# A change to a kernel

A Trainium2 kernel in raw Bass. Each change is traced through the code before it is run; then its result is given, and at the end why.

## The inputs

From the reference program:

~~~python
D_MODEL = 1024
BATCH = 1
SEQ = 512
DEPTH = 2
F32 = jnp.float32
N_MIXERS = 4
N_META = 16
EXPAND = 2
D_INNER = EXPAND * D_MODEL
RMS_EPS = 1e-6
LN_EPS = 1e-5
ROPE_THETA = 10000.0
Q_BLOCK = 128
HY_SHORT = 3
HY_EMB = 33
HY_BANDS = (HY_EMB - 1) // 2
HY_HIDDEN = 64
HY_SHORT_DECAY_PCT = 0.3
HY_LONG_DECAY_PCT = 1.5
HY_DECAY_TARGET = 1e-2
HY_FILTER_EPS = 1e-6
DA_HEAD_DIM = 64
DA_V_DIM = 2 * DA_HEAD_DIM
DA_HEADS = D_INNER // DA_V_DIM
DA_QK = DA_HEADS * 2 * DA_HEAD_DIM
DA_NORM_EPS = 1e-5
GDN_HEAD_DIM = 128
GDN_V_HEADS = D_INNER // GDN_HEAD_DIM
GDN_K_HEADS = GDN_V_HEADS // 2
GDN_QK = GDN_K_HEADS * GDN_HEAD_DIM
GDN_SHORT = 3
GDN_CHUNK = 64
CF_WIDTH = 31
N_A = (DEPTH + 3) // N_MIXERS
N_B = (DEPTH + 2) // N_MIXERS
N_C = (DEPTH + 1) // N_MIXERS
N_D = DEPTH // N_MIXERS
DEPTH_2 = 1
HEAD_DIM = 64
NEG_INF = -1e30
Q_BLOCK_2 = 64
A_HEADS = 8
IDX_HEADS = 8
IDX_DIM = 32
DSA_TOPK_MAX = 256
B_HEADS = 8
B_KV_HEADS = 2
B_GROUP = B_HEADS // B_KV_HEADS
CMP_LEN = 32
def setup_inputs(seed=0):
    out = dict(first_inputs(seed))
    for name, value in second_inputs(seed + 1).items():
        if name != "x":
            out[name + "_2"] = value
    return out
def setup_inputs(seed=0):
    import zlib
    import numpy as np
    out = dict(_drawn_inputs(seed))
    spreads = {}
    factors = {'hy_f_b1': 8.0,
     'hy_f_b2': 6.544,
     'hy_f_b3': 5.294,
     'hy_f_freq': 6.596,
     'da_subln': 3.635,
     'norm_mix_2': 4.785,
     'pe_k_2': 8.0,
     'w1_k_2': 2.672,
     'w2_k_2': 2.895,
     'pe_v_2': 3.696,
     'norm_ffn_2': 2.826,
     'b_group_2': 5.207,
     'b_expert_2': 6.355,
     'norm_final_2': 2.825}
    for name, (base, spread) in spreads.items():
        noise = np.random.default_rng([zlib.crc32(name.encode()), seed]).standard_normal(out[name].shape)
        drawn = base * np.exp(spread * noise) if base else spread * noise
        out[name] = jnp.asarray(drawn.astype(out[name].dtype))
    for name, factor in factors.items():
        out[name] = (out[name] * factor).astype(out[name].dtype)
    return out
~~~

## The kernel

This version passes the check below. Parts that the changes do not touch are left out, as marked.

~~~python
import math
import numpy as np
import concourse.bass as bass
from concourse import mybir
from contextlib import ExitStack
F32 = mybir.dt.float32
F32R = mybir.dt.float32r
I32 = mybir.dt.int32
U32 = mybir.dt.uint32
ALU = mybir.AluOpType
ACT = mybir.ActivationFunctionType
AX = mybir.AxisListType
T = 528
L = 512
NM = 16
D = 1024
# ... lines 17 to 24 left out
LAM_INIT = 0.8 - 0.6 * math.exp(-0.3)
# ... lines 26 to 30 left out
        self.handles, self.counts, self.table = {}, {}, {}
    def mark(self, name, *event):
        return self.step(name, event, 1)
    def land(self, name, *event):
        return self.step(name, event, 16)
    def step(self, name, event, by):
        self.counts[name] = self.counts.get(name, 0) + by
        self.table[name, event] = self.counts[name]
# ... lines 39 to 46 left out
    def wait_ge(self, name, *event):
        self.until(name, self.signals.reached(name, event))
    def own(self, name):
        self.until(name, self.signals.counts.get(name, 0))
# ... lines 51 to 55 left out
    def then_inc(self, handle, by):
        return self
# ... lines 58 to 63 left out
def mm3(e, out, l, r, start, stop):
    e.matmul(out, lhsT=l[0], rhs=r[0], start=start, stop=False)
    e.matmul(out, lhsT=l[0], rhs=r[1], start=False, stop=False)
    return e.matmul(out, lhsT=l[1], rhs=r[0], start=False, stop=stop)
def hi_part(e, hi, src, scale=1.0):
    return e.activation(hi, src, ACT.Copy, bias=0.0, scale=scale)
def lo_part(e, lo, src, hi):
    return e.tensor_tensor(lo, src, hi.bitcast(F32), ALU.subtract)
def act(e, out, in_, func, bias=0.0, scale=1.0, accum=None):
    return e.activation(out, in_, func, bias=bias, scale=scale, accum_out=accum)
def ts(e, out, a, s1, s2, op0, op1=None):
    if op1 is None:
        return e.tensor_scalar(out, a, s1, None, op0)
    return e.tensor_scalar(out, a, s1, s2, op0, op1)
def halves(x):
    return x.rearrange("p (a b) -> p a b", a=2)
# ... lines 80 to 86 left out
def build(nc, stack, I, C, out):
    S = Signals()
    mark, land = S.mark, S.land
    def sb(name, shape, dt, at):
        return nc.alloc_sbuf_tensor_at(name, shape, dt, offset=at, align_bytes=16)
    def wk(w, cols):
        return w.rearrange("(k p) c -> p k c", p=128)[:, :, cols[0]:cols[1]]
    chunks, first = [], {}
    def plan(name, *aps):
        first[name] = len(chunks)
# ... lines 97 to 163 left out
    NR, NS = 3, 2
# ... lines 165 to 174 left out
    def lo_by(i):
        pool = i in even_slots if i >= EX else i % 3 == 0
        return ("w.lo.pool", i) if pool and not gathered(i) else ("w.lo.vec", i)
    def raw_of(i):
        k, c, _ = chunks[i]
        x = raw[i % NR] if i < EX else ex_raw[(i - EX) % ER]
        return x[:, 0:k * c]
    def landing(i):
# ... lines 183 to 191 stand in the diff
    def each_chunk(engine, last):
        while upcoming[engine] <= min(last, len(chunks) - 1):
            upcoming[engine] += 1
            yield upcoming[engine] - 1
    def raw_free(w, i):
        if i >= EX + ER:
            w.wait_ge(*lo_by(i - ER))
        elif i >= EX + NR:
            mix_over(w)
        elif i >= NR:
            w.wait_ge(*lo_by(i - NR))
    def sync_weights(e, w, last):
        for i in each_chunk("sync", last):
            if gathered(i):
                continue
            raw_free(w, i)
            k, c, pieces = chunks[i]
            dst = raw_of(i).rearrange("p (k c) -> p k c", k=k)
            for where, src in pieces:
                e.dma_start(where(dst), src).then_inc(*land(landing(i), i))
# ... lines 212 to 220 left out
    def scalar_weights(e, w, last):
        for i in each_chunk("scalar", last):
            w.wait_ge(landing(i), i)
            if i >= EX + ES:
                w.wait_ge("w.done", i - ES)
            elif i == EX + 3:
# ... lines 227 to 234 stand in the diff
            if lo_by(i)[0] == f"w.lo.{engine}":
                w.wait_ge("w.hi", i)
                hi, lo = split_of(i)
                lo_part(e, lo, raw_of(i), hi).then_inc(*mark(*lo_by(i)))
    at = RING + 8192 * 7
    HN = at
    hn_h, hn_l = (sb(n, [128, 8, T], F32R, HN + 16896 * i) for i, n in enumerate(("hn_h", "hn_l")))
    at += 2 * 16896
    HT = at
    hT = sb("hT", [128, 8, T], F32, at)
    at += 16896
    ident = sb("ident", [128, 128], F32, at)
    ones = sb("ones", [128, 128], F32, at + 512)
    identr = sb("identr", [128, 128], F32R, at + 1024)
    VECN = 400
    vec = sb("vec", [128, VECN], F32, at + 1536)
    at = (at + 1536 + 4 * VECN + 24 + 31) // 32 * 32
    SQ = at
    sq = [sb(f"sq{i}", [128, T], F32, at + 2112 * i) for i in range(2)]
    at += 4224
    FREE = at
    ps = stack.enter_context(nc.psum_tensor("ps", [128, 8, 512], F32))
    bank = [ps[:, i, :] for i in range(8)]
    pairs = [ps[:, 2 * i:2 * i + 2, :] for i in range(4)]
    eps6, eps5 = vec[:, 396:397], vec[:, 397:398]
# ... lines 260 to 266 left out
    col, V, VPLACE = 0, {}, []
# ... lines 268 to 270 left out
        V[name] = vec[:, col:col + n]
# ... lines 272 to 321 left out
            e.tensor_copy(vec[:, 128 * b:128 * b + n], bank[b][:, 0:n]).then_inc(*mark("in.vec", "vec", b))
# ... lines 323 to 330 left out
    def scalar_rstd(e, w, x, src, n, width, eps, r, banks, ready):
        for k in range(width):
            ready(w, k)
            if k >= 2:
                w.wait_ge(f"{x}.pe", "sq", k - 2)
            act(e, sq[k % 2][:, 0:n], src(k), ACT.Square).then_inc(*mark(f"{x}.act", "sq", k))
        w.wait_ge("in.pool", "eps")
        w.wait_ge(f"{x}.pe", "sq", width - 1)
        half = n // 2 if n > 512 else n
        for i in range(n // half):
            act(e, r[:, half * i:half * i + half], banks[i][:, 0:half], ACT.Sqrt, bias=eps,
                scale=1.0 / (128 * width)).then_inc(*mark(f"{x}.act", "sqrt"))
    def tensor_rstd(e, w, x, n, width, banks):
        half = n // 2 if n > 512 else n
        w.wait_ge("in.pool", "ones")
        for k in range(width):
            w.wait_ge(f"{x}.act", "sq", k)
            for i in range(n // half):
                t = e.matmul(banks[i][:, 0:half], lhsT=ones[:], rhs=sq[k % 2][:, half * i:half * i + half],
                             start=(k == 0), stop=(k == width - 1))
            t.then_inc(*mark(f"{x}.pe", "sq", k))
    def vector_rstd(e, w, x, r):
        w.wait_ge(f"{x}.act", "sqrt")
        e.reciprocal(r, r).then_inc(*mark(f"{x}.vec", "r"))
        w.wait_ge(f"{x}.vec", "r")
    def scalar_norm(e, w, x, n, tmp):
        for k in range(8):
            w.wait_ge(f"{x}.vec", "scaled", k)
            hi_part(e, hn_h[:, k, 0:n], tmp[k % 2][:, 0:n]).then_inc(*mark(f"{x}.act", "hi", k))
    def vector_norm(e, w, x, src, g, n, tmp, r):
        for k in range(8):
            if k >= 2:
                w.wait_ge(f"{x}.act", "hi", k - 2)
                normed(w, x, k - 2)
            e.scalar_tensor_tensor(tmp[k % 2][:, 0:n], src(k), g[:, k:k + 1], r[:, 0:n], ALU.mult,
                                   ALU.mult).then_inc(*mark(f"{x}.vec", "scaled", k))
            if k % 2:
                w.wait_ge(f"{x}.act", "hi", k)
                lo_part(e, hn_l[:, k, 0:n], tmp[1][:, 0:n], hn_h[:, k, 0:n]).then_inc(*mark(f"{x}.vec", "lo", k))
    def gpsimd_norm(e, w, x, n, tmp):
        for k in range(0, 8, 2):
            w.wait_ge(f"{x}.act", "hi", k)
            lo_part(e, hn_l[:, k, 0:n], tmp[0][:, 0:n], hn_h[:, k, 0:n]).then_inc(*mark(f"{x}.pool", "lo", k))
    def normed(w, x, k):
        w.wait_ge(f"{x}.vec" if k % 2 else f"{x}.pool", "lo", k)
    def vector_post(e, w, x, y, g, n, r):
        for k in range(8):
            e.scalar_tensor_tensor(y[:, k, :], y[:, k, :], g[:, k:k + 1], r[:, 0:n], ALU.mult,
                                   ALU.mult).then_inc(*mark(f"{x}.vec", "scaled", k))
            if k % 2 == 0:
                w.wait_ge(f"{x}.vec", "scaled", k)
                e.tensor_tensor(hT[:, k, T - n:T], hT[:, k, T - n:T], y[:, k, :], ALU.add).then_inc(*mark(f"{x}.vec", "h", k))
    def gpsimd_post(e, w, x, y, n):
        for k in range(1, 8, 2):
            w.wait_ge(f"{x}.vec", "scaled", k)
            e.tensor_tensor(hT[:, k, T - n:T], hT[:, k, T - n:T], y[:, k, :], ALU.add).then_inc(*mark(f"{x}.pool", "h", k))
    def added(w, x, k):
        w.wait_ge(f"{x}.pool" if k % 2 else f"{x}.vec", "h", k)
    PH = FREE
# ... lines 390 to 446 left out
    def tensor_hyena(e, w):
        w.wait_ge("n0.act", "sqrt")
        for kind, x, step in HY:
            pr = pairs[step % 4]
            pair_free(w, step)
            if kind == "net":
                src = zT if x == 0 else hid0
# ... lines 454 to 462 left out
            wh, wl = parts(n)
# ... lines 464 to 480 left out
    def scalar_hyena(e, w):
        last = first["hyo", 0] - 1
        for kind, x, step in HY:
# ... lines 484 to 491 left out
            src = pr[:, :, 0:264]
# ... lines 493 to 499 left out
            if s < 3:
# ... lines 501 to 506 left out
                act(e, halves(cc[:]), src, ACT.Identity, bias=mb[:, q:q + 1],
                    scale=V["conv_w1"][:, q:q + 1]).then_inc(*mark("hy.act", "evicted", x))
# ... lines 509 to 517 left out
            e.scalar_tensor_tensor(x, y, -c, x, ALU.mult, ALU.add).then_inc(*mark("vec"))
# ... lines 519 to 525 left out
        for kind, x, step in HY:
# ... lines 527 to 543 left out
                e.scalar_tensor_tensor(cc[:], th[h][:], 1.0, cc[:], ALU.add, ALU.mult).then_inc(*mark("hy.vec", "silu", x))
                w.wait_ge("hy.vec", "silu", x)
                e.scalar_tensor_tensor(gg[:, c, :], gg[:, c, :], 0.5, cc[:], ALU.mult, ALU.mult).then_inc(*mark("hy.vec", "done", x))
# ... lines 547 to 560 left out
        for kind, x, step in HY:
# ... lines 562 to 590 left out
    at = RING
# ... lines 592 to 598 left out
    at = HN + 24576
# ... lines 600 to 610 left out
    yh = sb("yh", [128, 16, T], F32R, PH)
    yl = sb("yl", [128, 16, T], F32R, PH + 33792)
# ... lines 613 to 688 left out
            e.tensor_tensor(fsum[0:n, i, z, :], hp[0:n, m, 0:256], hp[0:n, m, 256:512], op).then_inc(*mark("cv.vec", "sum", c, i))
# ... lines 690 to 703 left out
                e.tensor_tensor(fsum[0:n, i, z, :], hp[0:n, m, 0:256], hp[0:n, m, 256:512], op).then_inc(*mark("cv.pool", "sum", c, i))
# ... lines 705 to 802 left out
    def vector_freq(e, w, c, z):
# ... lines 804 to 812 left out
        H, X = hcs[z % 2][0:fn, :], b0[0:fn, :]
# ... lines 814 to 967 left out
    def conv_over(w):
        w.wait_ge("cv.pe", "back", 7, 1)
# ... lines 970 to 972 left out
    def tensor_out(e, w, x, xh, xl, width, ready):
        half = width // 2
        for m in range(8):
            n = first[x, m]
            wh, wl = parts(n)
            pr = pairs[m % 4]
            if m >= 4:
                w.wait_ge(f"{x}.act", "evicted", m - 4)
            w.wait_ge(*lo_by(n))
            for i in range(2):
                for k in range(16):
                    ready(w, k)
                    t = mm3(e, pr[:, i, 0:half], (wh[:, k, :], wl[:, k, :]),
                            (xh[:, k, half * i:half * i + half], xl[:, k, half * i:half * i + half]), k == 0, k == 15)
            t.then_inc(*mark("w.done", n))
    def scalar_out(e, w, x, y, width, m, last):
        n = first[x, m]
        scalar_weights(e, w, min(n + 1, last))
        w.wait_ge("w.done", n)
# ... lines 992 to 1030 stand in the diff
    for i in range(2):
        qk_h.append(sb(f"qk_h{i}", [128, L + T], F32R, at))
        qk_l.append(sb(f"qk_l{i}", [128, L + T], F32R, at + 4160))
        vt_h.append(sb(f"vt_h{i}", [128, 5, 128], F32R, at + 8320))
        vt_l.append(sb(f"vt_l{i}", [128, 5, 128], F32R, at + 10880))
        zb.append(sb(f"zb{i}", [128, L], F32, at + 13440))
        at += 15488
    pT_h = sb("pT_h", [128, 4, L], F32R, at)
    pT_l = sb("pT_l", [128, 4, L], F32R, at + 8192)
    pM_h = sb("pM_h", [16, L], F32R, at + 16384)
# ... lines 1041 to 1066 stand in the diff
                DA.append(("pv", h - 1))
            if h < 15:
                DA.append(("unit", h + 1, i, 0))
            if i:
                DA.append(("turn_p", h, i - 1))
            elif h:
                DA.append(("turn_p", h - 1, 3))
            if i == 2 and h:
                DA.append(("mean_sq", h - 1))
# ... lines 1076 to 1084 stand in the diff
                DA.append(("turn_v", h + 1))
            if i in (1, 2) and h < 15:
                DA.append(("rotated", h + 1, i - 1))
    DA += [("turn_p", 15, 3), ("pv", 15), ("mean_sq", 15)]
    da_turn = {x: n for n, x in enumerate(x for x in DA if x[0] in ("turn_v", "turn_p", "normal"))}
    da_turn_at = list(da_turn)
    def unit_free(w, h, s, i):
        if h or s:
            h, s = (h, s - 1) if s else (h - 1, 3)
            w.wait_ge("da.vec" if s == 3 else "da.act", "unit", h, s, i)
    def turn_free(w, x):
        if da_turn[x]:
            was, *of = da_turn_at[da_turn[x] - 1]
            w.wait_ge("da.vec", {"turn_v": "v", "turn_p": "pT", "normal": "normal"}[was], *of)
    def unit_at(s, i):
        width = L if s in (0, 3) else T
# ... lines 1101 to 1111 stand in the diff
            s, i = of
            sync_weights(e, w, min(first["da", h, s] + 3, first["dao", 0] - 1))
            if s < 2 and i == 1:
                width = unit_at(s, i)[0]
                w.wait_ge("da.act", "unit", h, s, 1)
                if h:
# ... lines 1118 to 1131 stand in the diff
                width, half, a = unit_at(s, i)
                p = pbank[i]
# ... lines 1134 to 1140 stand in the diff
                else:
# ... lines 1142 to 1153 stand in the diff
            elif kind == "scores":
                i, = of
                w.wait_ge("da.vec", "qk", h, 0)
                w.wait_ge("da.vec", "qk", h, 1)
# ... lines 1158 to 1169 left out
            elif kind == "turn_p":
# ... lines 1171 to 1182 left out
                e.transpose(mbank[0:16, c], p[:, 0:16], ident[:]).then_inc(*mark("da.pe", "p16", h, i))
            elif kind == "pv":
# ... lines 1185 to 1187 left out
                w.wait_ge("da.vec", "v16", h)
# ... lines 1189 to 1193 left out
            elif kind == "mean_sq":
                w.wait_ge("da.act", "sq", h)
# ... lines 1196 to 1201 left out
    def tensor_normal(e, w, h, b):
        w.wait_ge("da.vec", "rms", h // 4)
        for j in range(4):
            t = e.matmul(b[:, 128 * j:128 * j + 128], lhsT=ms[:, 4 * h + j:4 * h + j + 1].broadcast_to([128, 128]), rhs=ident[:], start=True, stop=True)
        t.then_inc(*mark("da.pe", "normal", h))
    def vector_normal(e, w, h, b):
# ... lines 1208 to 1232 stand in the diff
                if s < 2:
                    if h:
                        w.wait_ge("da.vec", "qk", h - 1, s)
                    act(e, QR[s][:, sl], src, ACT.Copy, scale=0.125 if s == 0 else 1.0).then_inc(*mark("da.act", "unit", h, s, i))
                elif s == 2:
                    if h:
                        w.wait_ge("da.pe", "v16", h - 1)
# ... lines 1240 to 1248 stand in the diff
                d = slice(0, L) if s == 0 else slice(L, L + T)
                w.wait_ge("da.vec", "turned", h, s)
                if h >= 2:
                    w.wait_ge("da.pe", "scores", h - 2, 3, 1)
# ... lines 1253 to 1266 stand in the diff
                mx, ls = stat[:, z:z + 2], stat[:, z + 2:z + 4]
                p = [p0[i % 2], p1[i % 2]]
                for m in range(2):
                    w.wait_ge("da.vec", "max", h, i, m)
                    act(e, halves(p[m][:]), sc[m][:, :, 0:264], ACT.Exp, bias=mx[:, m:m + 1],
                        accum=ls[:, m:m + 1]).then_inc(*mark("da.act", "exp", h, i, m))
            elif kind == "weigh":
# ... lines 1274 to 1276 left out
                w.wait_ge("da.vec", "lam1", h, i)
                act(e, p[1][:], p[1][:], ACT.Copy, scale=ls[:, 1:2]).then_inc(*mark("da.act", "p1", h, i))
            elif kind == "turn_p":
# ... lines 1280 to 1284 left out
                hi_part(e, pT_h[:, :, c], tbank.rearrange("p (j q) -> p j q", j=4)).then_inc(*mark("da.act", "pT", h, i))
                if i == 3:
                    w.wait_ge("da.pe", "p16", h, 3)
                    hi_part(e, pM_h[:], mbank[0:16, :]).then_inc(*mark("da.act", "pM", h))
            elif kind == "pv":
                w.wait_ge("da.pe", "pv", h)
                act(e, og[:, h, :], mbank, ACT.Copy).then_inc(*mark("da.act", "og", h))
                if h >= 2:
                    w.wait_ge("da.pe", "ms", h - 2)
                act(e, sq[b][:, 0:L], mbank, ACT.Square).then_inc(*mark("da.act", "sq", h))
            elif kind == "mean_sq" and h % 4 == 3:
                c = ms[:, 4 * h - 12:4 * h + 4]
# ... lines 1297 to 1316 stand in the diff
                s, i = of
                n = first["da", h, s]
# ... lines 1319 to 1327 stand in the diff
                d = slice(0, L) if s == 0 else slice(L, L + T)
                w.wait_ge("da.pool", "rope", h, s)
                e.tensor_tensor(QR[s][:, 0:width], QR[s][:, 0:width], QS[s][:, 0:width], ALU.add).then_inc(*mark("da.vec", "turned", h, s))
                w.wait_ge("da.act", "qk", h, s)
# ... lines 1332 to 1341 stand in the diff
                mx, ls = stat[:, z:z + 2], stat[:, z + 2:z + 4]
                p = [p0[i % 2], p1[i % 2]]
                if h or i >= 2:
                    w.wait_ge("da.pe", "p16", *((h, i - 2) if i >= 2 else (h - 1, i + 2)))
                for m in range(2):
                    w.wait_ge("da.pe", "scores", h, i, m)
                    e.tensor_reduce(mx[:, m:m + 1], sc[m][:, :, 0:264], AX.XY, ALU.max, negate=True).then_inc(*mark("da.vec", "max", h, i, m))
            elif kind == "weigh":
# ... lines 1350 to 1353 left out
                e.reciprocal(ls, ls).then_inc(*mark("da.vec", "rsum", h, i))
                w.wait_ge("da.vec", "rsum", h, i)
                e.tensor_tensor(ls[:, 1:2], ls[:, 1:2], stat[:, 2:3], ALU.mult).then_inc(*mark("da.vec", "lam1", h, i))
                w.wait_ge("da.act", "p1", h, i)
                e.scalar_tensor_tensor(p[0][:], p[0][:], ls[:, 0:1], p[1][:], ALU.mult, ALU.add).then_inc(*mark("da.vec", "p", h, i))
            elif kind == "turn_p":
# ... lines 1360 to 1362 left out
                lo_part(e, pT_l[:, :, c], tbank.rearrange("p (j q) -> p j q", j=4), pT_h[:, :, c]).then_inc(*mark("da.vec", "pT", h, i))
                if i == 3:
                    w.wait_ge("da.act", "pM", h)
# ... lines 1366 to 1372 stand in the diff
                e.tensor_copy(ms[:, 4 * h:4 * h + 4], mbank[:, 384:388]).then_inc(*mark("da.vec", "ms", h))
                if h % 4 == 3:
                    c = ms[:, 4 * h - 12:4 * h + 4]
                    w.wait_ge("da.act", "rms", h // 4)
                    e.reciprocal(c, c).then_inc(*mark("da.vec", "rms", h // 4))
# ... lines 1378 to 1385 stand in the diff
                lo_weights(e, w, "pool", min(first["da", h, s] + 1, first["dao", 0] - 1))
# ... lines 1387 to 1393 stand in the diff
    def da_over(w):
        w.wait_ge("da.vec", "og", 15)
        w.wait_ge("da.act", "sq", 15)
        w.wait_ge("da.vec", "ms", 15)
        w.wait_ge("w.done", first["dao", 0] - 1)
        w.wait_ge("da.pe", "ms", 15)
        w.wait_ge("da.pool", "rope", 15, 1)
# ... lines 1401 to 1411 left out
    def og_split(w, h):
        w.wait_ge("dao.pool" if h % 2 else "dao.vec", "lo", h)
# ... lines 1414 to 1459 left out
                e.tensor_copy(pf[:], pi[:]).then_inc(*mark("vec"))
# ... lines 1461 to 1498 left out
    at = A + 24576
# ... lines 1500 to 1509 left out
    at = A + 29184
    R = [sb(f"R{i}", [128, L], F32, at + 2048 * i) for i in range(2)]
    X = [sb(f"X{i}", [128, L], F32, at + 4096 + 2048 * i) for i in range(2)]
# ... lines 1513 to 1518 left out
    at = B
# ... lines 1520 to 1534 left out
    at = B
# ... lines 1536 to 1542 left out
    PT = {"a": ((A + 37376, A + 41472), (A, A + 4096), (B + 22528, B + 26624), (B + 30720, B + 47104)),
          "b": ((A + 37376, A + 41472), (A + 16384, A + 20480), (B, B + 4096), (B + 8192, B + 12288))}
    PT = {z: [[sb(f"pt_{z}{k}{x}", [128, 4, 256], F32R, o) for x, o in zip("hl", at_)] for k, at_ in enumerate(PT[z])] for z in "ab"}
# ... lines 1546 to 1558 left out
    ROT = {0: (ka_h[:], ka_l[:], 0, 1.0, None), 1: (qi_h[:, 0, :], qi_l[:, 0, :], 2, 1.0, None),
# ... lines 1560 to 1573 left out
    def tensor_project(e, w, x):
        name, c, rot, over = PX[x]
        n = first[name]
        wh, wl = parts(n)
# ... lines 1578 to 1590 left out
    def scalar_project(e, w, x):
# ... lines 1592 to 1597 left out
        elif x in (9, 10):
            act(e, craw[x - 9][:, 0:L], b, ACT.Copy).then_inc(*mark("px.act", "left", x))
        elif x in values_at:
            w.wait_ge("cp.vec", "vc")
            act(e, vraw[x][:], b, ACT.Copy).then_inc(*mark("px.act", "left", x))
        else:
            hi, lo, tab, scale, plain = ROT[rot]
# ... lines 1605 to 1645 left out
    def vector_project(e, w, x):
        rot = PX[x][2]
        lo_weights(e, w, "vec", first[PX[x][0]] + 1)
        if rot is not None and ROT[rot][4]:
            hi, lo = ROT[rot][4]
            w.wait_ge("px.act", "plain", rot)
            lo_part(e, lo, R[rot % 2][:], hi).then_inc(*mark("px.vec", "plain", rot))
    def vector_rotated(e, w, rot):
        hi, lo = ROT[rot][0:2]
        r, s = R[rot % 2], X[rot % 2]
        w.wait_ge("px.pool", rot)
        e.tensor_tensor(r[:], r[:], s[:], ALU.add).then_inc(*mark("px.vec", "rotated", rot))
# ... lines 1658 to 1827 left out
    def half(r):
# ... lines 1829 to 1840 left out
    def place_of(n, r):
        z, i, a = PAIRS[n]
        c = slice(128 * (n % 2), 128 * (n % 2) + 128)
        hi, lo = PT["a" if z == "a" else "b"][2 * (n // 2 % 2) + r]
# ... lines 1845 to 1849 left out
    def tensor_gate(e, w, n):
        for x in pieces_of(n):
            z, g, j, p = PIECES[x]
            c = first["gate", z, g]
            wh, wl = parts(c)
# ... lines 1855 to 1979 left out
    def scalar_turn(e, w, n):
        for r in range(2):
            hi, lo, src = place_of(n, r)
# ... lines 1983 to 1994 left out
    def vector_turn(e, w, n):
        for r in range(2):
            hi, lo, src = place_of(n, r)
            w.wait_ge("at.act", "hi", n, r)
            lo_part(e, lo, src, hi).then_inc(*mark("at.vec", "lo", n, r))
    def tensor_compressed_out(e, w, c, a):
# ... lines 2001 to 2007 left out
        hi, lo = cT(i)
# ... lines 2009 to 2012 left out
    def tensor_product(e, w, c):
        z, i, a = PAIRS[2 * c]
        for r in range(2):
# ... lines 2016 to 2019 left out
            hi, lo = PT["a" if z == "a" else "b"][2 * (c % 2) + r]
# ... lines 2021 to 2092 left out
    at = B + 32768
# ... lines 2094 to 2096 left out
    at = A + 38400
# ... lines 2098 to 2165 left out
        wh, wl = parts(n)
# ... lines 2167 to 2259 left out
            e.tensor_reduce(l, cx[:], AX.X, ALU.add).then_inc(*mark("ns.vec", "sum", i))
# ... lines 2261 to 2461 left out
    at = A
# ... lines 2463 to 2474 left out
    before = sb("before", [128, 32, 32], F32, at + 8192)
# ... lines 2476 to 2758 left out
        e.scalar_tensor_tensor(s, s, 1.0, b[:, 0:256], ALU.add, ALU.mult).then_inc(*mark("mo.vec", "silu", n))
# ... lines 2760 to 2781 left out
        wh, wl = parts(c)
# ... lines 2783 to 2886 left out
            e.tensor_tensor(acc[:, j, :], acc[:, j, :], f[:, 0, :], ALU.add).then_inc(*mark("fin.vec", "sum", j))
# ... lines 2888 to 2995 left out
    lo, hi = math.log(1e-2) / 1.5, math.log(1e-2) / 0.3
# ... lines 2997 to 3049 left out
    arrays, I, C = {}, {}, {}
# ... lines 3051 to 3053 left out
        I[name] = nc.dram_tensor("in_" + name, a.shape, mybir.dt.from_np(a.dtype), kind="ExternalInput").ap()
# ... lines 3055 to 3057 left out
        C[name] = nc.dram_tensor("c_" + name, a.shape, mybir.dt.from_np(a.dtype), kind="ExternalInput").ap()
# ... lines 3059 to 3062 left out
~~~

## The check

Each version is built for the chip and then run in the instruction-level simulator with its race detector on. The run must end, and the outputs must be finite and agree with the reference within bounds. A version can fail by a data race, a semaphore race, a deadlock, NaN or inf, wrong values, a read of memory that it has not written, or a refusal by the build. The simulator fills memory that was never written with NaN and refuses most reads of bytes that still belong to an earlier tile. The race detector takes semaphore waits and drains, with what follows from them, as order. Queue order serves between TensorE's matmuls and transposes, except in the row-tile case below; on another engine it does not order a compute instruction's write after an earlier compute instruction's read, whatever the distance. It also counts as data races, when nothing orders them, two engines on one PSUM bank and 32-partition quadrant, reads included; two matmuls from different row tiles of one tiling mode into one bank and quadrant; and two Pool instructions in which different Q7 cores both read or both write the same 16 partitions, the cores being counted from each operand's start partition. A wait on an engine's compute instruction covers its earlier compute instructions. Most reads of SBUF or PSUM bytes last written under another tensor's name are refused, padding included.

## Change 1, to the kernel above

~~~diff
--- before.py
+++ after.py
@@ -183,9 +183,13 @@
         if i < EX:
             return f"w.raw{i % NR}"
         return f"w.gather{(i - EX) % ER}" if gathered(i) else f"w.expert{(i - EX) % ER}"
+    ASIDE = (first["da", 0, 1], first["da", 0, 2])
+    aside = []
     def split_of(i):
         k, c, _ = chunks[i]
         x = (whi[i % NS], wlo[i % NS]) if i < EX else (ex_hi[(i - EX) % ES], ex_lo[(i - EX) % ES])
+        if i in ASIDE:
+            x = aside[ASIDE.index(i)]
         return [y[:, 0:k * c] for y in x]
     def parts(i):
         return [y.rearrange("p (k c) -> p k c", k=chunks[i][0]) for y in split_of(i)]
@@ -227,8 +231,8 @@
                 w.wait_ge("ro.pe", "acc", 3, 1)
             elif i == EX + 2:
                 w.wait_ge("hnd")
-            elif i >= NS:
-                w.wait_ge("w.done", i - NS)
+            elif i >= NS and i not in ASIDE:
+                w.wait_ge("w.done", i - NS if i - NS not in ASIDE else i - 2 * NS)
             hi_part(e, split_of(i)[0], raw_of(i)).then_inc(*mark("w.hi", i))
     def lo_weights(e, w, engine, last):
         for i in each_chunk(engine, last):
@@ -992,39 +996,135 @@
         act(e, halves(y[:, m, :]), pairs[m % 4][:, :, 0:width // 2], ACT.Copy).then_inc(*mark(f"{x}.act", "evicted", m))
     oT = sb("oT", [128, 8, T], F32, HN)
     r1 = sb("r1", [128, T], F32, HN + 16896)
+    HALF = ((0, 272), (272, T))
+    BLOCKS = ((0, 16), (16, 144), (144, 272), (272, 400), (400, T))
+    BLOCKS_OF = ((0, 1, 2), (3, 4))
+    A = FREE
+    r1 = sb("r1", [128, T], F32, A + 84224)
+    lamv = sb("lamv", [128, 4, 64], F32, A + 88448)
+    stat = sb("stat", [128, 64], F32, A + 89472)
+    rt1, rt2 = stat[:, 24:29], stat[:, 32:37]
+    aside += [[sb(f"aside{i}{x}", [128, 1024], F32R, A + 67584 + 8192 * i + 4096 * j) for j, x in enumerate("hl")] for i in range(2)]
+    def tensor_sums(e, w, at, k, blocks, begin, end):
+        for j in blocks:
+            a = BLOCKS[j][0]
+            t = e.matmul(bank[6][:, at + j:at + j + 1], lhsT=sq[k % 2][:, a:a + 128], rhs=ones[:, 0:1],
+                         start=(begin and j == blocks[0]), stop=(end and j == blocks[-1]))
+        return t
+    def tensor_spread(e, w, r, z):
+        for j in BLOCKS_OF[z]:
+            a, b = BLOCKS[j]
+            t = e.matmul(bank[7 - z][:, a - HALF[z][0]:b - HALF[z][0]], lhsT=r[:, j:j + 1].broadcast_to([128, 128]),
+                         rhs=ident[:, 0:b - a], start=True, stop=True)
+        return t
+    def out_pair(m):
+        return pairs[m % 3][:, :, 0:264]
     def sync_hyo(e, w):
         conv_over(w)
         w.wait_ge("cv.vec", "fl", 7, 2)
         e.dma_start(hT[:].rearrange("p k t -> p (k t)"), hkeep).then_inc(*land("keep", "back"))
-        sync_weights(e, w, first["hyo", 7] + 3)
+        e.dma_start(lamv[:].rearrange("p a b -> p (a b)"),
+                    I["da_lambda"].rearrange("a b c -> a (b c)")[0, :].partition_broadcast(128)).then_inc(*land("lamv"))
+        sync_weights(e, w, first["da", 0, 1])
+        w.wait_ge(*lo_by(first["hyo", 5]))
+        w.wait_ge(*lo_by(first["hyo", 7]))
+        e.dma_start(cs_t[:], C["rope"][0]).then_inc(*land("rope"))
+        e.dma_start(sn_t[:], C["rope"][1]).then_inc(*land("rope"))
+        sync_weights(e, w, first["da", 0, 2])
     def tensor_hyo(e, w):
         conv_over(w)
-        tensor_out(e, w, "hyo", yh, yl, T, lambda w, k: w.wait_ge("cv.pool", "y", k // 2, k % 2))
-        w.wait_ge("hyo.act", "evicted", 7)
-        tensor_rstd(e, w, "p0", T, 8, bank[6:8])
+        w.wait_ge("in.pool", "ones")
+        for m in range(8):
+            n = first["hyo", m]
+            wh, wl = parts(n)
+            if m >= 3:
+                w.wait_ge("hyo.vec", "evicted", m - 3)
+            w.wait_ge(*lo_by(n))
+            for i in range(2):
+                c = slice(264 * i, 264 * i + 264)
+                for k in range(16):
+                    w.wait_ge("cv.pool", "y", k // 2, k % 2)
+                    t = mm3(e, out_pair(m)[:, i], (wh[:, k, :], wl[:, k, :]), (yh[:, k, c], yl[:, k, c]), k == 0, k == 15)
+            t.then_inc(*mark("w.done", n))
+            if m:
+                w.wait_ge("hyo.act", "sq", m - 1)
+                tensor_sums(e, w, 304, m - 1, range(5), m == 1, False).then_inc(*mark("hyo.pe", "sum", m - 1))
+        w.wait_ge("hyo.act", "sq", 7)
+        tensor_sums(e, w, 304, 7, range(5), False, True).then_inc(*mark("hyo.pe", "sum", 7))
+        w.wait_ge("hyo.vec", "r")
+        for z in range(2):
+            tensor_spread(e, w, rt1, z).then_inc(*mark("hyo.pe", "r", z))
     def scalar_hyo(e, w):
         conv_over(w)
         for m in range(8):
-            scalar_out(e, w, "hyo", oT, T, m, len(chunks))
-        scalar_rstd(e, w, "p0", lambda k: oT[:, k, :], T, 8, eps6, r1, bank[6:8], lambda w, k: w.own("hyo.act"))
+            n = first["hyo", m]
+            scalar_weights(e, w, n + 1 if m < 7 else first["da", 0, 2])
+            if m == 2:
+                w.wait_ge("hyo.vec", "lam0")
+                act(e, stat[:, 0:2], stat[:, 0:2], ACT.Exp).then_inc(*mark("hyo.act", "lam"))
+            if m == 6:
+                w.wait_ge("in.pool", "eps")
+                act(e, stat[:, 40:41], eps6, ACT.Sqrt).then_inc(*mark("hyo.act", "table"))
+            w.wait_ge("w.done", n)
+            if m >= 2:
+                w.wait_ge("hyo.pe", "sum", m - 2)
+            act(e, halves(sq[m % 2][:, 0:T]), out_pair(m), ACT.Square).then_inc(*mark("hyo.act", "sq", m))
+        w.wait_ge("hyo.pe", "sum", 7)
+        act(e, rt1, bank[6][:, 304:309], ACT.Sqrt, bias=eps6, scale=1.0 / D).then_inc(*mark("hyo.act", "sqrt"))
+        w.wait_ge("hyo.pe", "r", 1)
+        act(e, r1[:, 272:T], bank[6][:, 0:256], ACT.Copy).then_inc(*mark("hyo.act", "r"))
     def vector_hyo(e, w):
         conv_over(w)
         for m in range(8):
-            lo_weights(e, w, "vec", first["hyo", m] + 1)
-        vector_rstd(e, w, "p0", r1[:])
-        w.wait_ge("keep", "back")
-        vector_post(e, w, "p0", oT, V["post0"], T, r1)
+            lo_weights(e, w, "vec", first["hyo", m] + 1 if m < 7 else first["da", 0, 2])
+            if m == 2:
+                w.wait_ge("lamv")
+                e.tensor_tensor(lamv[:, 0, :], lamv[:, 0, :], lamv[:, 1, :], ALU.mult).then_inc(*mark("hyo.vec", "lamv"))
+                e.tensor_tensor(lamv[:, 2, :], lamv[:, 2, :], lamv[:, 3, :], ALU.mult).then_inc(*mark("hyo.vec", "lamv"))
+                w.wait_ge("hyo.vec", "lamv")
+                e.tensor_reduce(stat[:, 0:2], lamv[:, 0:4:2, :], AX.X, ALU.add).then_inc(*mark("hyo.vec", "lam0"))
+            if m == 3:
+                w.wait_ge("hyo.act", "lam")
+                e.tensor_tensor(stat[:, 2:3], stat[:, 1:2], stat[:, 0:1], ALU.subtract).then_inc(*mark("hyo.vec", "lam"))
+                w.wait_ge("hyo.vec", "lam")
+                ts(e, stat[:, 2:3], stat[:, 2:3], -LAM_INIT, None, ALU.add).then_inc(*mark("hyo.vec", "lam1"))
+                ts(e, stat[:, 3:4], V["subln"], 0.5 * (1.0 - LAM_INIT), None, ALU.mult).then_inc(*mark("hyo.vec", "lam1"))
+            w.wait_ge("hyo.act", "sq", m)
+            ts(e, halves(oT[:, m, :]), out_pair(m), V["post0"][:, m:m + 1], None, ALU.mult).then_inc(*mark("hyo.vec", "evicted", m))
+        w.wait_ge("hyo.act", "sqrt")
+        e.reciprocal(rt1, rt1).then_inc(*mark("hyo.vec", "r"))
     def gpsimd_hyo(e, w):
         conv_over(w)
         for m in range(8):
-            lo_weights(e, w, "pool", first["hyo", m] + 1)
-        w.wait_ge("keep", "back")
-        gpsimd_post(e, w, "p0", oT, T)
-    def hyo_over(w):
-        w.wait_ge("w.done", first["hyo", 7])
-        w.wait_ge("p0.vec", "h", 6)
-        w.wait_ge("p0.pool", "h", 7)
-    A = FREE
+            lo_weights(e, w, "pool", first["hyo", m] + 1 if m < 7 else first["da", 0, 2])
+    def vector_step(e, w, z):
+        c = slice(*HALF[z])
+        r = r1[:, c] if z else bank[7][:, 0:272]
+        def low(k):
+            w.wait_ge("n1.act", "hi", z, k)
+            e.scalar_tensor_tensor(hn_l[:, k, c], hT[:, k, c], V["pre1"][:, k:k + 1], hn_h[:, k, c].bitcast(F32), ALU.mult,
+                                   ALU.subtract).then_inc(*mark("n1.vec", "lo", z, k))
+        w.wait_ge("hyo.pe", "r", z)
+        if z:
+            w.wait_ge("hyo.act", "r")
+        for k in range(8):
+            w.wait_ge("hyo.vec", "evicted", k)
+            e.tensor_tensor(oT[:, k, c], oT[:, k, c], r, ALU.mult).then_inc(*mark("n1.vec", "scaled", z, k))
+            w.wait_ge("n1.vec", "scaled", z, k)
+            w.wait_ge("keep", "back")
+            e.tensor_tensor(hT[:, k, c], hT[:, k, c], oT[:, k, c], ALU.add).then_inc(*mark("n1.vec", "h", z, k))
+            if k:
+                low(k - 1)
+        low(7)
+    def scalar_step(e, w, z, k):
+        c = slice(*HALF[z])
+        w.wait_ge("n1.vec", "h", z, k)
+        hi_part(e, hn_h[:, k, c], hT[:, k, c], V["pre1"][:, k:k + 1]).then_inc(*mark("n1.act", "hi", z, k))
+        if k >= 2:
+            w.wait_ge("n1.pe", "sum", z, k - 2)
+        else:
+            w.wait_ge("hyo.pe", "sum", 6 + k)
+        act(e, sq[k % 2][:, c], hT[:, k, c], ACT.Square).then_inc(*mark("n1.act", "sq", z, k))
     og = sb("og", [128, 16, L], F32, A)
     at = A + 32768
     qk_h, qk_l, vt_h, vt_l, zb = [], [], [], [], []
@@ -1041,26 +1141,21 @@
     pM_l = sb("pM_l", [16, L], F32R, at + 18432)
     at += 20480
     p0 = [sb(f"p0{i}", [128, T], F32, at + 2112 * i) for i in range(2)]
-    lamv = sb("lamv", [128, 4, 64], F32, at + 4224)
-    stat = sb("stat", [128, 64], F32, at + 4224 + 1024)
     ms = sb("ms", [128, 64], F32, at + 5504 + 4224)
     qr1, qs1 = (sb(n, [128, T], F32, at + 5504 + 2112 * i) for i, n in enumerate(("qr1", "qs1")))
     at += 5504 + 4224 + 256
+    rrb = sb("rrb", [128, T], F32, at)
+    tz = sb("tz", [128, 256], F32, at + 2112)
+    at += 2112 + 1024
     assert at <= TOP
     spare = [RING + 8192 * i + 4096 for i in range(7)]
     cs_t, sn_t, qr0, qs0, p1a, p1b, ov = (sb(f"sp{i}", [128, T], F32, s) for i, s in enumerate(spare))
     p1 = [p1a, p1b]
-    rr = sb("rr", [128, T], F32, A)
-    dtmp = [sb(f"dtmp{i}", [128, T], F32, A + 2112 * (i + 1)) for i in range(2)]
     sc = [ps[:, 2 + 2 * m:4 + 2 * m, :] for m in range(2)]
     tbank, mbank, pbank = bank[6], bank[7], [bank[0], bank[1]]
     QR, QS = (qr0, qr1), (qs0, qs1)
-    DA = []
-    for s in range(4):
-        DA += [("unit", 0, s, 0), ("unit", 0, s, 1)]
-        if s in (1, 2):
-            DA.append(("rotated", 0, s - 1))
-    DA += [("v16", 0), ("turn_v", 0)]
+    DA = [("unit", 0, s, i) for s in range(3) for i in range(2)]
+    DA += [("unit", 0, 3, 0), ("silu", 0, 0), ("unit", 0, 3, 1), ("v16", 0), ("turn_v", 0), ("rotated", 0, 0), ("silu", 0, 1), ("rotated", 0, 1)]
     for h in range(16):
         for i in range(4):
             if i == 1 and h:
@@ -1076,9 +1171,13 @@
             if i == 3 and h < 15:
                 DA.append(("v16", h + 1))
             DA.append(("scores", h, i))
+            if i == 3 and h < 15:
+                DA.append(("silu", h + 1, 0))
             if h < 15:
                 DA.append(("unit", h + 1, i, 1))
             DA.append(("weigh", h, i))
+            if i == 3 and h < 15:
+                DA.append(("silu", h + 1, 1))
             if i == 2 and h > 4:
                 DA.append(("normal", h - 5))
             if i == 3 and h < 15:
@@ -1101,11 +1200,6 @@
         half = width // 2
         return width, half, T - width + half * i
     def sync_da(e, w):
-        hyo_over(w)
-        e.dma_start(cs_t[:], C["rope"][0]).then_inc(*land("rope"))
-        e.dma_start(sn_t[:], C["rope"][1]).then_inc(*land("rope"))
-        e.dma_start(lamv[:].rearrange("p a b -> p (a b)"),
-                    I["da_lambda"].rearrange("a b c -> a (b c)")[0, :].partition_broadcast(128)).then_inc(*land("rope"))
         for kind, h, *of in DA:
             if kind != "unit":
                 continue
@@ -1118,14 +1212,37 @@
                     w.wait_ge("da.vec", "turned", h - 1, s)
                 for j in range(4):
                     e.dma_start(QS[s][32 * j:32 * j + 32, 0:width], QR[s][32 * (j ^ 1):32 * (j ^ 1) + 32, 0:width]).then_inc(*land(f"swap{s}", h))
+    def first_bank(s, i):
+        return bank[(2, 4, 0)[s] + i]
+    def tensor_first(e, w, s, i, k):
+        n = first["da", 0, s]
+        wh, wl = parts(n)
+        width, half, a = unit_at(s, i)
+        w.wait_ge(*lo_by(n))
+        w.wait_ge("n1.vec", "lo", i, k)
+        t = mm3(e, first_bank(s, i)[:, 0:half], (wh[:, k, :], wl[:, k, :]), (hn_h[:, k, a:a + half], hn_l[:, k, a:a + half]), k == 0, k == 7)
+        if k == 7:
+            t.then_inc(*(mark("w.done", n) if i else mark("da.pe", "unit", 0, s)))
+    def tensor_first_head(e, w):
+        w.wait_ge("hyo.vec", "evicted", 7)
+        w.wait_ge("hyo.act", "r")
+        for z in range(2):
+            for k in range(8):
+                w.wait_ge("n1.act", "sq", z, k)
+                tensor_sums(e, w, 304, k, BLOCKS_OF[z], k == 0 and z == 0, k == 7 and z == 1).then_inc(*mark("n1.pe", "sum", z, k))
+                for s in range(2 if z else 3):
+                    tensor_first(e, w, s, z, k)
+        for k in range(8):
+            tensor_first(e, w, 2, 1, k)
+        w.wait_ge("n1.vec", "r")
+        for z in range(2):
+            tensor_spread(e, w, rt2, z).then_inc(*mark("n1.pe", "r", z))
     def tensor_da(e, w):
-        hyo_over(w)
-        tensor_rstd(e, w, "n1", T, 8, bank[6:8])
-        w.wait_ge("n1.act", "sqrt")
+        tensor_first_head(e, w)
         for x in DA:
             kind, h, *of = x
             b = h % 2
-            if kind == "unit":
+            if kind == "unit" and (h or of[0] == 3):
                 s, i = of
                 n = first["da", h, s]
                 wh, wl = parts(n)
@@ -1134,7 +1251,7 @@
                 w.wait_ge(*lo_by(n))
                 unit_free(w, h, s, i)
                 for k in range(8):
-                    normed(w, "n1", k)
+                    w.wait_ge("n1.vec", "lo", 1, k)
                     t = mm3(e, p[:, 0:half], (wh[:, k, :], wl[:, k, :]), (hn_h[:, k, a:a + half], hn_l[:, k, a:a + half]), k == 0, k == 7)
                 if i:
                     t.then_inc(*mark("w.done", n))
@@ -1142,12 +1259,15 @@
                     t.then_inc(*mark("da.pe", "unit", h, s))
             elif kind == "v16":
                 w.wait_ge("da.act", "unit", h, 2, 1)
+                w.wait_ge("n1.act", "r", 0)
                 if h >= 2:
                     w.wait_ge("da.vec", "ms", h - 2)
                 e.transpose(mbank[0:16, 384:512], ov[:, 0:16], ident[:]).then_inc(*mark("da.pe", "v16", h))
             elif kind == "turn_v":
                 w.wait_ge("da.act", "unit", h, 2, 1)
                 turn_free(w, x)
+                w.wait_ge("n1.act", "r", 0)
+                w.wait_ge("n1.act", "r", 1)
                 for j in range(4):
                     t = e.transpose(tbank[:, 128 * j:128 * j + 128], ov[:, 16 + 128 * j:144 + 128 * j], ident[:])
                 t.then_inc(*mark("da.pe", "v", h))
@@ -1208,25 +1328,45 @@
         w.wait_ge("da.pe", "normal", h)
         w.wait_ge("da.vec", "og", h)
         e.tensor_tensor(og[:, h, :], og[:, h, :], b, ALU.mult).then_inc(*mark("da.vec", "normal", h))
+    def scalar_first(e, w, s, i):
+        width, half, a = unit_at(s, i)
+        sl = slice(half * i, half * i + half)
+        if i:
+            w.wait_ge("w.done", first["da", 0, s])
+        else:
+            w.wait_ge("da.pe", "unit", 0, s)
+        act(e, (QR[0], QR[1], ov)[s][:, sl], first_bank(s, i)[:, 0:half], ACT.Copy,
+            scale=0.125 if s == 0 else 1.0).then_inc(*mark("da.act", "unit", 0, s, i))
+    def scalar_first_head(e, w):
+        for z in range(2):
+            for k in range(8):
+                scalar_step(e, w, z, k)
+                if z and 2 <= k < 5:
+                    scalar_first(e, w, k - 2, 0)
+            if z == 0:
+                scalar_weights(e, w, first["da", 0, 3])
+        w.wait_ge("n1.pe", "sum", 1, 7)
+        act(e, rt2, bank[6][:, 304:309], ACT.Sqrt, bias=eps6, scale=1.0 / D).then_inc(*mark("n1.act", "sqrt"))
+        for s in range(3):
+            scalar_first(e, w, s, 1)
+        for z in range(2):
+            a, b = HALF[z]
+            w.wait_ge("n1.pe", "r", z)
+            act(e, rrb[:, a:b], bank[7 - z][:, 0:b - a], ACT.Copy).then_inc(*mark("n1.act", "r", z))
     def scalar_da(e, w):
-        hyo_over(w)
-        w.wait_ge("da.vec", "lam0")
-        act(e, stat[:, 0:2], stat[:, 0:2], ACT.Exp).then_inc(*mark("da.act", "lam"))
-        scalar_rstd(e, w, "n1", lambda k: hT[:, k, :], T, 8, eps6, rr, bank[6:8], lambda w, k: added(w, "p0", k))
-        scalar_norm(e, w, "n1", T, dtmp)
-        w.own("n1.act")
-        w.wait_ge("n1.vec", "lo", 7)
-        w.wait_ge("n1.pool", "lo", 6)
+        scalar_first_head(e, w)
         for kind, h, *of in DA:
             b = h % 2
-            if kind == "unit":
+            if kind == "unit" and (h or of[0] == 3):
                 s, i = of
                 n = first["da", h, s]
                 width, half, a = unit_at(s, i)
                 sl = slice(half * i, half * i + half)
                 src = pbank[i][:, 0:half]
                 scalar_weights(e, w, min(n + 1, first["dao", 0] - 1))
-                if i:
+                if s == 3:
+                    w.wait_ge("da.vec", "unit", h, s, i)
+                elif i:
                     w.wait_ge("w.done", n)
                 else:
                     w.wait_ge("da.pe", "unit", h, s)
@@ -1240,9 +1380,9 @@
                         w.wait_ge("da.pe", "v", h - 1)
                     act(e, ov[:, sl], src, ACT.Copy).then_inc(*mark("da.act", "unit", h, s, i))
                 else:
-                    if h >= 2:
-                        w.wait_ge("da.vec", "og", h - 2)
-                    act(e, zb[b][:, sl], src, ACT.Tanh, scale=0.5).then_inc(*mark("da.act", "unit", h, s, i))
+                    if h or i:
+                        w.wait_ge("da.vec", "silu", *((h, 0) if i else (h - 1, 1)))
+                    act(e, tz[:], zb[b][:, sl], ACT.Tanh, scale=0.5).then_inc(*mark("da.act", "unit", h, s, i))
             elif kind == "rotated":
                 s, = of
                 width = L if s == 0 else T
@@ -1253,14 +1393,17 @@
                 hi_part(e, qk_h[b][:, d], QR[s][:, 0:width]).then_inc(*mark("da.act", "qk", h, s))
             elif kind == "turn_v":
                 w.wait_ge("da.pe", "v", h)
+                w.wait_ge("n1.vec", "r")
                 if h >= 2:
                     w.wait_ge("da.pe", "pv", h - 2)
-                hi_part(e, vt_h[b][:, 0:4, :], tbank.rearrange("p (j d) -> p j d", j=4)).then_inc(*mark("da.act", "v", h))
+                for j in range(4):
+                    hi_part(e, vt_h[b][:, j, :], tbank[:, 128 * j:128 * j + 128], rt2[:, j + 1:j + 2]).then_inc(*mark("da.act", "v", h))
             elif kind == "v16":
                 w.wait_ge("da.pe", "v16", h)
+                w.wait_ge("n1.vec", "r")
                 if h >= 2:
                     w.wait_ge("da.pe", "pv", h - 2)
-                hi_part(e, vt_h[b][0:16, 4, :], mbank[0:16, 384:512]).then_inc(*mark("da.act", "v16", h))
+                hi_part(e, vt_h[b][0:16, 4, :], mbank[0:16, 384:512], rt2[0:16, 0:1]).then_inc(*mark("da.act", "v16", h))
             elif kind == "scores":
                 i, = of
                 z = 8 + 8 * (i % 2)
@@ -1297,20 +1440,16 @@
                 w.wait_ge("da.vec", "ms", h)
                 act(e, c, c, ACT.Sqrt, bias=eps5, scale=1.0 / 128).then_inc(*mark("da.act", "rms", h // 4))
     def vector_da(e, w):
-        hyo_over(w)
+        for z in range(2):
+            vector_step(e, w, z)
+        w.wait_ge("n1.act", "sqrt")
+        e.reciprocal(rt2, rt2).then_inc(*mark("n1.vec", "r"))
+        lo_weights(e, w, "vec", first["da", 0, 3])
         w.wait_ge("rope")
-        e.tensor_tensor(lamv[:, 0, :], lamv[:, 0, :], lamv[:, 1, :], ALU.mult).then_inc(*mark("da.vec", "lamv"))
-        e.tensor_tensor(lamv[:, 2, :], lamv[:, 2, :], lamv[:, 3, :], ALU.mult).then_inc(*mark("da.vec", "lamv"))
-        w.own("da.vec")
-        e.tensor_reduce(stat[:, 0:2], lamv[:, 0:4:2, :], AX.X, ALU.add).then_inc(*mark("da.vec", "lam0"))
-        w.wait_ge("da.act", "lam")
-        e.tensor_tensor(stat[:, 2:3], stat[:, 1:2], stat[:, 0:1], ALU.subtract).then_inc(*mark("da.vec", "lam"))
-        w.own("da.vec")
-        ts(e, stat[:, 2:3], stat[:, 2:3], -LAM_INIT, None, ALU.add).then_inc(*mark("da.vec", "lam"))
-        ts(e, stat[:, 3:4], V["subln"], 0.5 * (1.0 - LAM_INIT), None, ALU.mult).then_inc(*mark("da.vec", "lam"))
-        vector_rstd(e, w, "n1", rr[:])
-        vector_norm(e, w, "n1", lambda k: hT[:, k, :], V["pre1"], T, dtmp, rr)
-        w.own("da.vec")
+        w.wait_ge("n1.act", "r", 0)
+        w.wait_ge("n1.act", "r", 1)
+        for t in (cs_t, sn_t):
+            e.tensor_tensor(t[:], t[:], rrb[:], ALU.mult).then_inc(*mark("n1.vec", "rope"))
         for kind, h, *of in DA:
             b = h % 2
             if kind == "unit":
@@ -1319,9 +1458,16 @@
                 lo_weights(e, w, "vec", min(n + 1, first["dao", 0] - 1))
                 if s == 3:
                     sl = slice(256 * i, 256 * i + 256)
-                    w.wait_ge("da.act", "unit", h, s, i)
-                    e.scalar_tensor_tensor(zb[b][:, sl], zb[b][:, sl], 1.0, pbank[i][:, 0:256], ALU.add,
-                                           ALU.mult).then_inc(*mark("da.vec", "unit", h, s, i))
+                    if i:
+                        w.wait_ge("w.done", n)
+                    else:
+                        w.wait_ge("da.pe", "unit", h, s)
+                    e.tensor_tensor(zb[b][:, sl], pbank[i][:, 0:256], rrb[:, 16 + 256 * i:272 + 256 * i], ALU.mult).then_inc(*mark("da.vec", "unit", h, s, i))
+            elif kind == "silu":
+                i, = of
+                sl = slice(256 * i, 256 * i + 256)
+                w.wait_ge("da.act", "unit", h, 3, i)
+                e.scalar_tensor_tensor(zb[b][:, sl], tz[:], 1.0, zb[b][:, sl], ALU.add, ALU.mult).then_inc(*mark("da.vec", "silu", h, i))
             elif kind == "rotated":
                 s, = of
                 width = L if s == 0 else T
@@ -1332,10 +1478,13 @@
                 lo_part(e, qk_l[b][:, d], QR[s][:, 0:width], qk_h[b][:, d]).then_inc(*mark("da.vec", "qk", h, s))
             elif kind == "turn_v":
                 w.wait_ge("da.act", "v", h)
-                lo_part(e, vt_l[b][:, 0:4, :], tbank.rearrange("p (j d) -> p j d", j=4), vt_h[b][:, 0:4, :]).then_inc(*mark("da.vec", "v", h))
+                for j in range(4):
+                    e.scalar_tensor_tensor(vt_l[b][:, j, :], tbank[:, 128 * j:128 * j + 128], rt2[:, j + 1:j + 2], vt_h[b][:, j, :].bitcast(F32), ALU.mult,
+                                           ALU.subtract).then_inc(*mark("da.vec", "v", h))
             elif kind == "v16":
                 w.wait_ge("da.act", "v16", h)
-                lo_part(e, vt_l[b][0:16, 4, :], mbank[0:16, 384:512], vt_h[b][0:16, 4, :]).then_inc(*mark("da.vec", "v16", h))
+                e.scalar_tensor_tensor(vt_l[b][0:16, 4, :], mbank[0:16, 384:512], rt2[0:16, 0:1], vt_h[b][0:16, 4, :].bitcast(F32), ALU.mult,
+                                       ALU.subtract).then_inc(*mark("da.vec", "v16", h))
             elif kind == "scores":
                 i, = of
                 z = 8 + 8 * (i % 2)
@@ -1366,7 +1515,7 @@
                     lo_part(e, pM_l[:], mbank[0:16, :], pM_h[:]).then_inc(*mark("da.vec", "pM", h))
             elif kind == "pv":
                 w.wait_ge("da.act", "og", h)
-                w.wait_ge("da.vec", "unit", h, 3, 1)
+                w.wait_ge("da.vec", "silu", h, 1)
                 e.scalar_tensor_tensor(og[:, h, :], og[:, h, :], stat[:, 3:4], zb[b][:], ALU.mult, ALU.mult).then_inc(*mark("da.vec", "og", h))
             elif kind == "mean_sq":
                 w.wait_ge("da.pe", "ms", h)
@@ -1378,8 +1527,6 @@
             elif kind == "normal":
                 vector_normal(e, w, h, tbank)
     def gpsimd_da(e, w):
-        hyo_over(w)
-        gpsimd_norm(e, w, "n1", T, dtmp)
         for kind, h, *of in DA:
             if kind == "unit":
                 s, i = of
@@ -1387,7 +1534,7 @@
                 if s < 2 and i == 1:
                     width = unit_at(s, i)[0]
                     c = slice(T - width, T)
-                    w.wait_ge("rope")
+                    w.wait_ge("n1.vec", "rope")
                     w.wait_ge(f"swap{s}", h)
                     e.tensor_tensor(QR[s][:, 0:width], QR[s][:, 0:width], cs_t[:, c], ALU.mult).then_inc(*mark("da.pool", "rope", h, s))
                     e.tensor_tensor(QS[s][:, 0:width], QS[s][:, 0:width], sn_t[:, c], ALU.mult).then_inc(*mark("da.pool", "rope", h, s))
~~~

### Trace

1. Hunks in order.
 - `ASIDE`/`aside`: chunks da(0,1) and da(0,2) get their own split buffers, and the `w.done` wait in `scalar_weights` changes to match.
 - Hyo phase: three PSUM pairs, sums in bank 6 columns 304:309, spreads in banks 7 and 6. `r1`, `lamv`, `stat` move to A+84224, A+88448 and A+89472. Semaphores `hyo.pe`, `hyo.act`, `hyo.vec` and `lamv` are used; the lambda work moves here.
 - `vector_step`/`scalar_step`: residual add and unnormalised `hn`, in column halves 0:272 and 272:528.
 - Da buffers: `rrb` and `tz` added, `rr` and `dtmp` removed. The `DA` list gains `silu`.
 - `tensor_first_head`/`scalar_first_head`: head 0, units 0 to 2, in banks 2..5, 0, 1.
 - `turn_v`, `v16`, unit 3: the row factor is applied late. `hyo_over` and the n1 norm helpers are removed.

2. Weight slots, NS = 2, with a = first da(0,0) directly after hyo 7. Chunk a waits `w.done` a-2. Chunks a+1 and a+2 use aside without a wait. Chunk a+3 has a+1 in ASIDE, so it waits a-1 (hyo 7), the previous user of that parity. Chunk a+4 waits a; a+5 waits a+3. Each is the true previous user.

3. Do the aside bytes, A+67584 to A+83968, collide? `yl` ends at 33792+33792 = 67584. Their first write is in scalar's m = 7 call, after `w.done` of hyo 6. PE passed every `cv.pool y` wait in m = 0, so conversion has ended. Later `pT_h` (from A+63744) through `pM_l` reuse these bytes; scalar has by then waited `w.done` of da(0,2) in `scalar_first(2,1)`, and vector's `pT_l` follows `da.act pT`. Ordered.

4. Hyo loop. At m = 0, PE fills pair 0, scalar squares it after `w.done`, vector evicts it after `sq`. At m = 3, PE reuses pair 0 after `evicted 0`, which also follows scalar's read. At m = 7 it waits `evicted 4`. The `sq` slot is rewritten after `sum m-2`. Scalar's m = 7 weights need raw a+2, which needs lo of hyo 7, which vector or pool does at m = 6. That does not depend on `sq 7`, so there is no cycle.

5. Bank 6 flags. Only the first sum (k = 0, first block) has start; it clears the bits of the whole bank, so columns 305..308 overwrite first and then add, the `has_written` rule of the Trainium skill's PSUM page. The big groups are in banks 0..5. The spreads start bank 6 again only after `hyo.vec r`, which follows scalar's Sqrt read. The n1 sums wait `hyo.act r`; blocks 3 and 4 of z = 1 find clear bits because the z = 0 start cleared them.

6. Bank collisions. Vector reads bank 7 throughout z = 0, while PE writes banks 0, 2, 4 and 6. PE writes bank 7 next at the `rt2` spread, after `n1.vec r`, later in vector's queue than both steps. Scalar reads banks 2, 4 and 0 at z = 1, k = 2, 3, 4 while PE writes 3, 5 and 6, then 1. Unit (0,3) in banks 0 and 1 passes `unit_free`, which waits `da.act unit 0 2 i`. `turn_v` and `v16` wait the `n1.act r` events before touching banks 6 and 7.

7. `oT` and `hn_h` share HN. `hn_h[k,c]` is written after `n1.vec h z k`, whose add was the last reader of `oT[k,c]`. The z = 0 write covers 0:272 and z = 1 still reads `oT` 272:528, so the halves are disjoint. PE's first halves read up to column 272 for s = 0 (16:272) and 264 for s = 1, 2. The second half of s = 1 starts at 264 and waits `lo 1 k`, which covers the z = 0 lo.

8. `sq` in n1: k = 0 waits `hyo.pe sum 6` (slot 0) and k = 1 waits sum 7. For z = 1 the first two writes hit 272:528, while PE's z = 0 sums read 0:272 at most. Disjoint.

9. Values. Hn is hT times pre1 without r. Q and k get r through `cs_t` and `sn_t` scaled by `rrb`; v gets `rt2` column j+1 after the transpose and column 0 for the 16 meta rows; z is multiplied by `rrb[16+256i..]`. The spread gives out[p,n] = r[n,j] through `ident`. Tanh takes 0.5·z and silu forms (tanh+1)·z, with the 0.5 still in `stat[:,3:4]`. The algebra agrees.

10. `cs_t` and `sn_t` lie in the upper halves of ring slots 0 and 1, earlier than before. Sync waits lo of hyo 5 and 7; raw a+1 already waited lo of a-2, hyo 6. All three last full-size raw buffers are read. Which ring slot is raw is left out.

11. Does dropping scalar's `da.vec og h-2` wait expose `zb`? Vector now both reads `zb` (og) and writes it (unit 3), and queue order does not serve. After og(h-2), vector's weigh at head h-1, i = 1 waits `da.act p1`, which waited a later `da.vec lam1`. That chain orders the write. `tz` is rewritten after `silu` of the previous half.

12. Deadlock at the head. Vector's lo of a+3 needs hi of a+3, which scalar makes between z = 0 and z = 1 after `w.done` hyo 7; its raw waits lo of a, done in hyo. If pool owns a+3, pool first does both ropes: these need `n1.vec rope`, which needs units 0 to 2, and the swaps, which need units 0 and 1 only. PE's spread precedes unit (0,3), so nothing loops back. Vector evicts unit (0,3,0), scalar does Tanh, vector does `silu` 0, then unit (0,3,1): forward order.

13. Operands: `tensor_tensor` and `scalar_tensor_tensor` have at most one PSUM tensor. The pointer scale on Copy is an ordinary ScalarE operand. No Pool instruction touches PSUM.

14. Space: with hT ending at RING+108032, `SQ` = RING+111200 and FREE = RING+115424. The new end is A+97344 = RING+212768. RING and TOP are left out; if RING is 0 this is 224 bytes under 208 KiB. The assert cannot be decided here.

15. The line `r1 = sb("r1", ..., HN + 16896)` stays and a second `sb("r1", ...)` follows. All uses bind to the second, so no access reaches the old bytes. The Trainium skill does not say whether the name may repeat. The `lamv` DMA comes right after `conv_over` and `fl`; conv's use of those bytes is left out.

16. Weighing: no printed line yields a race, cycle or wrong value. The riskiest new access is `hn_h` over `oT`, closed by `w.wait_ge("n1.vec", "h", z, k)`. Remaining doubts are the repeated name, the space limit and the early `lamv` load. The forecast is a pass.

Verdict before the run: it passes the check (chance of passing: 64 in 100).

### Result

The version passed the check. It also gave the right result on a Trainium2 chip.

## Why change 1 passed

A near version deadlocked:

~~~text
DeadlockException: Deadlock detected!
simulate(): machine quiescent with 30 timeline(s) still parked — deadlock:
  core 0 I-10629: parked on SemWait { wait: SyncWait { sync_type: semaphore, id: 145, ant_name: Some("s_w_hi"), wait_mode: sem_ge_imm, wait_value: Some(46), wait_reg: None }, receive_overhead_ns: 35 }
  core 0 I-18617: parked on SemWait { wait: SyncWait { sync_type: semaphore, id: 172, ant_name: Some("s_da_vec"), wait_mode: sem_ge_imm, wait_value: Some(10), wait_reg: None }, receive_overhead_ns: 12 }
[cut]
~~~

From that version to this one:

~~~diff
--- before.py
+++ after.py
@@ -1155,6 +1155,6 @@
     tbank, mbank, pbank = bank[6], bank[7], [bank[0], bank[1]]
     QR, QS = (qr0, qr1), (qs0, qs1)
-    DA = [("unit", 0, s, i) for s in range(4) for i in range(2)]
-    DA += [("v16", 0), ("turn_v", 0), ("silu", 0, 0), ("rotated", 0, 0), ("silu", 0, 1), ("rotated", 0, 1)]
+    DA = [("unit", 0, s, i) for s in range(3) for i in range(2)]
+    DA += [("unit", 0, 3, 0), ("silu", 0, 0), ("unit", 0, 3, 1), ("v16", 0), ("turn_v", 0), ("rotated", 0, 0), ("silu", 0, 1), ("rotated", 0, 1)]
     for h in range(16):
         for i in range(4):
~~~

The riskiest place is the single buffer `tz`, shared by both halves of unit 3. Scalar's second `Tanh` waits `w.wait_ge("da.vec", "silu", *((h, 0) if i else (h - 1, 1)))`, so vector must reach silu(0,0) before anything that needs scalar past unit(0,3,1). The passing list orders `("unit", 0, 3, 0), ("silu", 0, 0), ("unit", 0, 3, 1), ("v16", 0)`.

The near version put both unit-3 halves, then `("v16", 0), ("turn_v", 0)`, before `("silu", 0, 0)`. Scalar then stops in unit(0,3,1) for silu(0,0). Vector stops in v16 at `w.wait_ge("da.act", "v16", h)`, an increment that scalar issues only after that stopped instruction. Each waits for the other; this rule comes from the code's order on two queues.

On the printed marks silu(0,0) would be the 8th `da.vec` increment there: two units, one v16, four turn_v, then silu. The message's `s_da_vec` wait for 10 is likely a downstream waiter for qk(0,0), and the `s_w_hi` wait for 46 another; neither names the pair. Later heads keep `("silu", h + 1, 0)` before `("unit", h + 1, i, 1)`, with v16 earlier but after the first half only.

The trace in hindsight. Step 12 decided it: "Vector evicts unit (0,3,0), scalar does Tanh, vector does `silu` 0, then unit (0,3,1)" is exactly the order the near version broke, though the step did not mention v16 standing behind it. Step 1 is wrong on two small points: only `r1` changes address, since `lamv` and `stat` already stood at A+88448 and A+89472, and the norm helpers stay defined, only their n1 calls being removed. The pass settles the repeated `r1` name, the space limit (the end at RING+212768) and the early `lamv` load. Step 2 rested on the unprinted chunk order, step 10 on the unprinted ring layout, and steps 14 and 15 on left-out lines.

To carry over. When a one-deep buffer passes between two engines that walk one shared schedule, check that its consumer's entry stands before any entry where the consumer's engine waits on what the producer issues at or after its next entry for that buffer.
